# A change to a kernel

A Trainium2 kernel in raw Bass. Each change is traced through the code before it is run; then its result is given, and at the end why.

## The inputs

From the reference program:

~~~python
D_MODEL = 1024
BATCH = 1
SEQ = 256
DEPTH = 2
N_A_LAYERS = DEPTH // 2
N_B_LAYERS = DEPTH - N_A_LAYERS
SSM_EXPAND = 2
D_INNER = SSM_EXPAND * D_MODEL
SSM_HEAD_DIM = 64
SSM_HEADS = D_INNER // SSM_HEAD_DIM
SSM_GROUPS = 4
SSM_STATE = 128
CONV_WIDTH = 4
CHUNK = 256
CONV_DIM = D_INNER + 2 * SSM_GROUPS * SSM_STATE
SSM_IN_DIM = D_INNER + CONV_DIM + SSM_HEADS
MLA_HEADS = 16
QK_NOPE = 64
QK_ROPE = 32
V_HEAD = 64
Q_LORA = 384
KV_LORA = 256
ROPE_BASE = 10000.0
Q_BLOCK = 128
MLA_IN_DIM = Q_LORA + MLA_HEADS * V_HEAD
EPS = 1e-6
MIX_WIDTH = D_MODEL
ATT_WIDTH = MIX_WIDTH // 2
FOURIER_WIDTH = MIX_WIDTH - ATT_WIDTH
N_HEADS = 8
HEAD_DIM = ATT_WIDTH // (2 * N_HEADS)
V_HEAD_DIM = 2 * HEAD_DIM
N_FGROUPS = 4
FGROUP_DIM = FOURIER_WIDTH // N_FGROUPS
IN_COLS = 3 * ATT_WIDTH + FOURIER_WIDTH
D_FF = ((8 * D_MODEL + 3 * 256 - 1) // (3 * 256)) * 256
LN_EPS = 1e-5
SUBLN_EPS = 1e-5
ALPHA = (2.0 * DEPTH) ** 0.25
BETA = (8.0 * DEPTH) ** -0.25
LAMBDA_STD = 0.1
def setup_inputs(seed=0):
    out = dict(first_inputs(seed))
    for name, value in second_inputs(seed + 1).items():
        if name != "x":
            out[name + "_2"] = value
    return out
def setup_inputs(seed=0):
    import zlib
    import numpy as np
    out = dict(_drawn_inputs(seed))
    spreads = {}
    factors = {'g_pre': 4.7,
     'ssm_conv_b': 4.995,
     'ssm_g_out': 7.182,
     'kv_g_in': 8.0,
     'kv_g_latent': 8.0,
     'mla_g_q': 8.0,
     'g_final': 5.251,
     'ln_in_g_2': 5.166,
     'ln_in_b_2': 3.84,
     'lam_params_2': 2.725,
     'subln_g_2': 40.258,
     'b_f_2': 35.855,
     'ln1_g_2': 3.946,
     'ln1_b_2': 3.719,
     'ln2_g_2': 3.865,
     'ln2_b_2': 10.217}
    for name, (base, spread) in spreads.items():
        noise = np.random.default_rng([zlib.crc32(name.encode()), seed]).standard_normal(out[name].shape)
        drawn = base * np.exp(spread * noise) if base else spread * noise
        out[name] = __import__('jax').numpy.asarray(drawn.astype(out[name].dtype))
    for name, factor in factors.items():
        out[name] = (out[name] * factor).astype(out[name].dtype)
    return out
~~~

## The kernel

This version passes the check below. Parts that the changes do not touch are left out, as marked.

~~~python
import math
from contextlib import ExitStack
import numpy as np
import concourse.bass as bass
from concourse import mybir
F32 = mybir.dt.float32
F32R = mybir.dt.float32r
I32 = mybir.dt.int32
ACT = mybir.ActivationFunctionType
ALU = mybir.AluOpType
AX = mybir.AxisListType.X
P = 128
S = 256
T = S // P
D = 1024
KT = D // P
DEPTH = 2
D_INNER, SSM_HEADS, SSM_GROUPS, SSM_STATE, SSM_HD = 2048, 32, 4, 128, 64
CONV_DIM, CONV_W = D_INNER + 2 * SSM_GROUPS * SSM_STATE, 4
HPG = SSM_HEADS // SSM_GROUPS
GW = D_INNER // SSM_GROUPS
MH, NOPE, ROPE, VH = 16, 64, 32, 64
QKD = NOPE + ROPE
HR = ROPE // 2
Q_LORA, KV_LORA = 384, 256
EPS = 1e-6
NH, HD, VD = 8, 32, 64
ATT_W = 512
NG, GD = 4, 128
D_FF = 2816
# ... lines 31 to 34 left out
RAW, SPL = 3, 4
AHEAD = 3
DT_AT, CUM_AT, CB_AT = 1, 7, 9
FF_UNITS = D_FF // S
def lambda_init(layer):
    return 0.8 - 0.6 * math.exp(-0.3 * layer)
# ... lines 41 to 50 left out
    plan = [("bc", i) for i in range(4)] + [("xs", i) for i in range(8)]
# ... lines 52 to 78 left out
X_USES = score_bank_uses()
# ... lines 80 to 87 left out
NU = len(UNITS)
UNIT = {name: n for n, name in enumerate(UNITS)}
# ... lines 90 to 99 stand in the diff
    plan += [(("y", g, j), "v") for g in range(SSM_GROUPS) for j in range(2)]
    plan += [(("h1", t, b), "v") for t in range(T) for b in range(2)]
    plan += [(("ckv", 0), "v"), (("cq", 0), "v"), (("cq", 1), "v")]
    plan += [(("qk", 0), "a"), (("qk", 1), "a")]
    for h in range(MH):
# ... lines 105 to 108 left out
        plan += [(("pt", h), "v")]
    plan += [(("o", 3), "v")]
# ... lines 111 to 121 stand in the diff
    return plan
FILLS = fill_plan()
FILL = {name: n for n, (name, _) in enumerate(FILLS)}
def emptied(n):
    by = FILLS[n][1]
    return by, sum(1 for _, e in FILLS[:n + 1] if e == by)
TAB, TAB_W = {}, 0
for _name, _w in (("ident", P), ("tri", P), ("mask3", 3 * P), ("causal", 3 * P), ("dist", T * S),
                  ("cos_s", T * S), ("sin_s", T * S), ("cos_c", P), ("nsin_c", P), ("inv", HR),
                  ("q_scale", 4)):
    TAB[_name] = (TAB_W, TAB_W + _w)
# ... lines 133 to 144 stand in the diff
    with ExitStack() as ctx:
        def sb(name, shape, dt=F32):
            return ctx.enter_context(nc.sbuf_tensor(name, shape, dt))
        def sem(name):
            return ctx.enter_context(nc.semaphore(name))
# ... lines 150 to 152 left out
        ahi = sb("ahi", [P, KT, S], F32R)
        alo = sb("alo", [P, KT, S], F32R)
        bhi = sb("bhi", [P, KT, S], F32R)
        blo = sb("blo", [P, KT, S], F32R)
        res = sb("res", [P, T, D])
# ... lines 158 to 169 left out
        arena = sb("arena", [P, 13312])
        ps = ctx.enter_context(nc.psum_tensor("ps", [P, 8, 512], F32))
        G = [ps[:, i, :] for i in range(4)]
        X = [ps[:, 4 + i, :] for i in range(2)]
# ... lines 174 to 179 stand in the diff
            return vec[:, VEC[name][0] + i:VEC[name][0] + i + n]
        def rowv(name):
            return row[:, ROW[name][0]:ROW[name][1]]
        ident = const("ident")
        tri = const("tri")
        at = [0]
        def scal(n):
            at[0] += n
            assert at[0] <= 960
            return small[:, at[0] - n:at[0]]
# ... lines 190 to 204 left out
        oss = scal(2 * NH)
        ors = scal(2 * NH)
# ... lines 207 to 213 stand in the diff
        bct = arena[:, 9728:11776].rearrange("p (k c) -> p k c", k=8)
        mring = arena[:, 9728:9728 + MR * S].rearrange("p (r c) -> p r c", r=MR)
# ... lines 216 to 224 left out
        xn = arena[:, 0:2048].rearrange("p (t c) -> p t c", t=T)
# ... lines 226 to 237 left out
        ptr = arena[:, 12032:12800].rearrange("p (r c) -> p r c", r=2)
        rtmp = arena[:, 12800:13312]
# ... lines 240 to 254 stand in the diff
        ws_done, dt_t, narrow_out, krope_psum = (
            sem("ws_done"), sem("dt_t"), sem("narrow_out"), sem("krope_psum"))
        x_in = [sem(f"x_in{t}") for t in range(T)]
        ident_in, tab_in, vec_in, wf_in = sem("ident_in"), sem("tab_in"), sem("vec_in"), sem("wf_in")
        row_in, pos_in, wsm_in = sem("row_in"), sem("pos_in"), sem("wsm_in")
        w_loaded = [sem(f"w_loaded{i}") for i in range(RAW)]
        w_hi, w_lo_v, w_lo_p, w_used = sem("w_hi"), sem("w_lo_v"), sem("w_lo_p"), sem("w_used")
        par_in = [sem("par_in0"), sem("par_in1")]
        tp_full = sem("tp_full")
        tp_hi = sem("tp_hi")
        tp_v, tp_a = sem("tp_v"), sem("tp_a")
# ... lines 266 to 269 left out
        xn_done = sem("xn_done")
# ... lines 271 to 284 left out
        acc_psum, acc_read, lead_t0 = sem("acc_psum"), sem("acc_read"), sem("lead_t0")
# ... lines 286 to 290 left out
        q_rope, k_rope = sem("q_rope"), sem("k_rope")
        s_psum, s_max, p_done = sem("s_psum"), sem("s_max"), sem("p_done")
        o_psum, o_gated = sem("o_psum"), sem("o_gated")
        r_final = sem("r_final")
# ... lines 295 to 300 stand in the diff
        ln_mv, ln_rs, ln_done = sem("ln_mv"), sem("ln_rs"), sem("ln_done")
# ... lines 302 to 308 left out
            def until(self, name, ahead=AHEAD):
                while self.n < min(UNIT[name] + 1 + ahead, NU):
                    self.one(self.n)
                    self.n += 1
        def made(eng, name):
            eng.wait_ge(w_used, UNIT[name] + 1)
        def wait_emptied(eng, f):
            by, n = emptied(f)
            eng.wait_ge(tp_v if by == "v" else tp_a, n)
# ... lines 318 to 345 left out
        def _(pe):
# ... lines 347 to 404 left out
            def fill(name):
                f = FILL[name]
                if f >= 4:
                    wait_emptied(pe, f - 2)
                return bank_of(f)
            def turn_pair(name, src, c0, n=2):
                bank = fill(name)
                for k in range(n):
                    for t in range(T):
                        tr = pe.transpose(bank[:, k * S + t * P:k * S + (t + 1) * P],
                                          src[:, t, c0 + k * P:c0 + (k + 1) * P], ident)
                tr.then_inc(tp_full, 1)
# ... lines 417 to 425 left out
            def keep_busy(bank, n):
                for _ in range(n):
                    pe.matmul(bank, ones[:, :], ones[:, :].unsqueeze(1).to_broadcast([P, 4, P]),
                              start=True, stop=True)
            def narrow_turn(bank, c0):
                for t in range(T):
                    tr = pe.transpose(bank[:, c0 + t * 32:c0 + (t + 1) * 32],
                                      cumt[:, t * P:(t + 1) * P], ident[0:32, 0:32])
                return tr
# ... lines 435 to 443 stand in the diff
                bank = fill(("xs", i))
                for t in range(T):
                    for k in range(2):
                        tr = pe.transpose(bank[:, t * S + k * P:t * S + (k + 1) * P],
                                          xsf[:, i % 2, k, t * P:(t + 1) * P], ident)
                tr.then_inc(tp_full, 1)
            def group_products(g):
# ... lines 451 to 456 left out
                pe.matmul(X[g % 2][:, S:S + P], bct[:, g, P:S], bct[:, 4 + g, P:S], start=True,
                          stop=True, skip_group_check=True).then_inc(cb_psum, 1)
# ... lines 459 to 594 left out
            def half_products(name, t, b, ah, al, kts, bank, first, last):
                s_ = first_half_ready(name)
                c = slice(b * 512, (b + 1) * 512)
                for i, k in enumerate(kts):
                    rest_ready(name, (i + 1) * D)
                    wh = whi[:, s_, i * D:(i + 1) * D][:, c]
                    wl = wlo[:, s_, i * D:(i + 1) * D][:, c]
                    h_ = ah[:, k, t * P:(t + 1) * P]
                    l_ = al[:, k, t * P:(t + 1) * P]
                    pe.matmul(bank, h_, wh, start=first and i == 0, stop=False, skip_group_check=True)
                    pe.matmul(bank, h_, wl, start=False, stop=False, skip_group_check=True)
# ... lines 606 to 612 stand in the diff
                for t, b, n in order:
                    name, kts, ready = names[n]
                    if t == 0 and b == 0:
                        ready()
# ... lines 617 to 628 stand in the diff
                for n, (name, kts, ready) in enumerate(names[:whole]):
# ... lines 630 to 636 stand in the diff
                    bank = fill((*name, t, b))
                    for k in range(4):
                        c = (4 * b + k) * P
                        tr = pe.transpose(bank[:, k * P:(k + 1) * P], res[:, t, c:c + P], ident)
                    tr.then_inc(tp_full, 1)
            def y_ready(i):
                def ready():
                    wait_emptied(pe, FILL["y", i // 2, i % 2])
# ... lines 645 to 657 left out
            def turn_tile_when(name, t):
                n = 2 * name[1] + (0 if name[0] == "h" else 1)
# ... lines 660 to 666 stand in the diff
                                     i == 0, i == 1)
            for t in range(T):
                wait_emptied(pe, FILL["h1", t, 1])
                mm = tile_products(("ckv", 0), t, ahi, alo, range(KT), KT, KV_LORA, [G[t]], True, True)
# ... lines 671 to 674 left out
                else:
                    mm.then_inc(w_used, 1)
            narrow(X[0][0:32, 0:S], ahi, alo, slice(32, 64)).then_inc(ckv_psum, 1)
            cq_tile(0, 1).then_inc(w_used, 1)
            pe.wait_ge(narrow_out, 2)
            narrow_turn(X[1], 0).then_inc(krope_psum, 1)
# ... lines 681 to 835 left out
            o_half(3, 0, 1).then_inc(acc_psum, 1)
# ... lines 837 to 842 stand in the diff
                for t in range(T):
                    pe.wait_ge(acc_read, 4 * acc + 2 * (t + 1))
# ... lines 845 to 860 stand in the diff
                    if n < 32:
# ... lines 862 to 881 left out
                    for j, (a, b) in enumerate(steps):
                        mm = pe.matmul(o, a, b, start=(first and j == 0), stop=(last and j == 2),
                                       skip_group_check=True)
                    if done:
                        mm.then_inc(w_used, 1)
# ... lines 887 to 892 stand in the diff
                        pe.wait_ge(ds_max, 2 * NH * l + 2 * h)
                    for t in range(T):
                        for c in range(2):
                            n = 2 * h + c
                            rr = slice(n % 4 * HD, (n % 4 + 1) * HD)
                            mm = pe.matmul(X[c][:, t * S:(t + 1) * S],
                                           qkt[rr, n // 4, t * P:(t + 1) * P], qkt[rr, 4 + n // 4, :],
                                           start=True, stop=True, skip_group_check=True)
                            if t == T - 1:
# ... lines 902 to 928 stand in the diff
                    for k in range(T):
                        for t in range(T):
                            tr = pe.transpose(bank[:, k * S + t * P:k * S + (t + 1) * P],
                                              dar[:, h % 2, t, k * P:(k + 1) * P], ident)
                    tr.then_inc(tp_full, 1)
                def diff_pv(h):
                    wait_emptied(pe, FILL["dpt", l, h])
                    o = slice(h * VD, (h + 1) * VD)
                    for t in range(T):
                        for k in range(T):
                            mm = pe.matmul(G[2 + t][:, o],
                                           dpt[:, h % 2, k * S + t * P:k * S + (t + 1) * P],
                                           v2[:, k, o], start=(k == 0), stop=(k == T - 1),
                                           skip_group_check=True)
                    mm.then_inc(do_psum, 1)
# ... lines 944 to 947 left out
                for h in range(NH + 1):
# ... lines 949 to 958 left out
                    if h >= 1:
# ... lines 960 to 982 stand in the diff
                def gate_up(j):
                    for i in range(2):
                        if i == 0:
                            pe.wait_ge(gu_done, T * (FF_UNITS * l + max(j, 3) - (j == 2) * 2))
                        streamed(("gu", l, j, i), ahi, alo, range(4 * i, 4 * i + 4), 4, 512,
                                 [[X[0]], [X[1]]], i == 0, i == 1)
                def ff_turn(j):
                    pe.wait_ge(gu_done, T * (FF_UNITS * l + j + 1))
# ... lines 991 to 995 left out
                for j in range(2, FF_UNITS):
                    gate_up(j)
                    ff_turn(j - 1)
                    if j < FF_UNITS - 1:
                        if j == 2:
                            pe.wait_ge(acc_read, 4 * (3 + 2 * l))
                        name, kts = down(j - 2)
                        wait_emptied(pe, FILL["ff", l, j - 2])
                        streamed(name, bhi, blo, kts, 2, D, [[G[0], G[2]], [G[1], G[3]]], j == 2, False)
                def last_ready(d):
                    def ready():
                        wait_emptied(pe, FILL["ff", l, d])
                    return ready
                tail = [(*down(d), last_ready(d)) for d in range(FF_UNITS - 3, FF_UNITS)]
# ... lines 1010 to 1016 stand in the diff
            def link(ins):
                step[0] += 1
                ins.then_inc(act_step, 1)
                act.wait_ge(act_step, step[0])
            def split_one(u):
                act.wait_ge(w_loaded[u % RAW], 16 * (u // RAW + 1))
                if u >= SPL:
                    act.wait_ge(w_used, u - SPL + 1)
# ... lines 1025 to 1059 left out
            def halves_hi(name, dst, k0, gain=None, n=2, also=None):
                f = FILL[name]
                act.wait_ge(tp_full, f + 1)
                bank = bank_of(f)
                if gain is None:
                    ins = act.copy(dst[:, k0:k0 + n, :], bank[:, 0:n * S].rearrange("p (k c) -> p k c", k=n))
                else:
                    for d_, k_, g_, i_ in [(dst, k0, *gain)] + (also or []):
                        for k in range(n):
                            ins = act.activation(d_[:, k_ + k, :], bank[:, k * S:(k + 1) * S],
                                                 ACT.Identity, scale=vcol(g_, i_ + k))
                ins.then_inc(tp_hi, 1)
# ... lines 1072 to 1274 left out
            for h in range(MH):
# ... lines 1276 to 1292 left out
                if h == 7:
                    act.wait_ge(half_done, T)
                    for t in range(T):
                        part_ready(("gate", 3), t, 6)
                        act.activation(gb[:, t, 512:1024], G[2 + t], ACT.Tanh, scale=half_scale[:, t:t + 1]
                                       ).then_inc(gate_tanh, 1)
# ... lines 1299 to 1304 stand in the diff
            split.until(("vu", 0, 0), 0)
            squares(N_F, lambda t: res[:, t, :], D, lambda t: act.wait_ge(acc_read, 4 + 2 * (t + 1)),
                    lambda t: first_hi() if t == 0 else None)
            dscale = HD ** -0.5
            for l in range(DEPTH):
                if l:
                    split.until(("vu", l, 0), 0)
                    tile_hi(("h", l), 0)
# ... lines 1313 to 1326 stand in the diff
                    if i < 2:
                        for j in range(2):
                            ins = act.activation(qkt[:, 2 * i + j, :], bank[:, j * S:(j + 1) * S], ACT.Identity,
                                                 scale=const("q_scale")[:, 2 * i + j:2 * i + j + 1])
# ... lines 1331 to 1337 left out
                def probs(n):
                    act.wait_ge(ds_max, 2 * NH * l + n + 1)
                    m = nmax[:, 2 * (n % 2):2 * (n % 2) + 2]
                    h, c = n // 2, n % 2
                    for t in range(T):
                        s_ = (h * 2 + c) * T + t
                        ins = act.activation(dpr[:, h % 2, c, t, :], dsr[:, n % 2, t, :], ACT.Exp,
                                             bias=m[:, t:t + 1], scale=-1.0,
# ... lines 1346 to 1360 stand in the diff
                    if h >= 2:
                        act.wait_ge(do_psum, NH * l + h - 1)
                    act.copy(dpt[:, h % 2, :], TP[f % 2]).then_inc(tp_a, 1)
                probs(0)
                probs(1)
                for h in range(NH + 1):
                    if h + 1 < NH:
                        if h >= 1:
                            act.wait_ge(da_done, NH * l + h)
# ... lines 1370 to 1380 left out
                    if h == 5:
                        made(act, ("vu", l, 3))
                        for t in range(T):
# ... lines 1384 to 1399 stand in the diff
                    stage_split(("gu", l, j, 1))
                    made(act, ("gu", l, j, 1))
                    if j >= 2:
                        act.wait_ge(gu_done, T * (FF_UNITS * l + j - 1))
# ... lines 1404 to 1413 left out
        def _(dve):
            step = [0]
            def link(ins):
                step[0] += 1
                ins.then_inc(dve_step, 1)
                dve.wait_ge(dve_step, step[0])
# ... lines 1420 to 1442 left out
            def halves_lo(name, hi, lo, k0, gain=None, n=2, also=None):
                f = FILL[name]
                dve.wait_ge(tp_hi, HI_COUNT[f])
                bank = bank_of(f)
                if gain is None:
                    ins = dve.tensor_tensor(lo[:, k0:k0 + n, :],
                                            bank[:, 0:n * S].rearrange("p (k c) -> p k c", k=n),
                                            hi[:, k0:k0 + n, :].bitcast(F32), ALU.subtract)
                else:
                    for h_, l_, k_, g_, i_ in [(hi, lo, k0, *gain)] + (also or []):
                        for k in range(n):
                            ins = dve.scalar_tensor_tensor(
                                l_[:, k_ + k, :], bank[:, k * S:(k + 1) * S], vcol(g_, i_ + k),
                                h_[:, k_ + k, :].bitcast(F32), ALU.mult, ALU.subtract)
                ins.then_inc(tp_v, 1)
# ... lines 1458 to 1495 left out
            def trig_second():
# ... lines 1497 to 1501 left out
                for l in range(DEPTH):
# ... lines 1503 to 1510 stand in the diff
                for t in range(T):
# ... lines 1512 to 1590 left out
            def mixw(h):
                dve.wait_ge(e_done, h + 1)
                m = mring[:, h % MR, :].rearrange("p (t c) -> p t c", t=T)
                c = cbm[:, h // HPG, :].rearrange("p (b c) -> p b c", b=3)[:, 0:3:2, :]
                dve.tensor_tensor(m, m, c, ALU.mult).then_inc(m_done, 1)
# ... lines 1596 to 1606 left out
            def y_out(g):
                dve.wait_ge(y_head, (g + 1) * HPG)
                b = ((G[2], G[3]), (TP[0], TP[1]))[g % 2]
# ... lines 1610 to 1619 stand in the diff
                    y_out(p // 4 - 1)
# ... lines 1621 to 1660 left out
            def add_half(n, t, b, name, scale, dst):
                if (t, b) == (1, 1):
                    made(dve, name)
# ... lines 1664 to 1670 stand in the diff
                    f = FILL[(*name, t, b)]
                    dve.wait_ge(tp_hi, HI_COUNT[f])
                    a = (slice(None), slice(4 * b, 4 * b + 4), slice(t * P, (t + 1) * P))
                    dve.tensor_tensor(alo[a], TP[f % 2].rearrange("p (k c) -> p k c", k=4),
                                      ahi[a].bitcast(F32), ALU.subtract).then_inc(tp_v, 1)
# ... lines 1676 to 1855 left out
            centre(0, 0)
# ... lines 1857 to 1872 stand in the diff
                dve.tensor_copy(v2[:, 1, :], G[3]).then_inc(v_done, 1)
                for i in QK_ORDER[:2]:
                    split.until(("qk", l, i))
                def scores_max(n):
                    dve.wait_ge(ds_psum, 2 * NH * l + n + 1)
                    if n >= 2:
                        dve.wait_ge(dp_done, 2 * NH * l + n - 1)
# ... lines 1880 to 1885 left out
                    ins.then_inc(ds_max, 1)
                def combine(h):
                    dve.wait_ge(dp_done, 2 * NH * l + 2 * h + 2)
                    if h >= 2:
                        dve.wait_ge(tp_full, FILL["dpt", l, h - 2] + 1)
# ... lines 1891 to 1894 left out
                    for t in range(T):
                        ins = dve.scalar_tensor_tensor(dar[:, h % 2, t, :], dpr[:, h % 2, 1, t, :],
                                                       cf[:, t:t + 1], dpr[:, h % 2, 0, t, :],
# ... lines 1898 to 1908 stand in the diff
                    if h + 1 < NH:
# ... lines 1910 to 1915 left out
                    if h < NH:
# ... lines 1917 to 1922 stand in the diff
                    link(dve.tensor_tensor(
                        o_, G[2 + t].rearrange("p (h w) -> p h w", w=VD),
                        drc.rearrange("p (h c t) -> p h c t", c=2, t=T)[:, :, 0, t].unsqueeze(2).to_broadcast([P, NH, VD]), ALU.mult))
# ... lines 1926 to 1943 stand in the diff
                norm_half(acc, 0, 0, out_unit)
# ... lines 1945 to 1949 left out
                tile_lo(("hm", l), 0)
# ... lines 1951 to 1956 left out
                tile_lo(("hm", l), 1)
# ... lines 1958 to 1981 left out
                if more:
# ... lines 1983 to 1994 stand in the diff
                    norm_half(acc, 1, 1, out_unit)
# ... lines 1996 to 1999 left out
        def _(pool):
            step = [0]
            def link(ins):
                step[0] += 1
                ins.then_inc(pool_step, 1)
                pool.wait_ge(pool_step, step[0])
# ... lines 2006 to 2091 left out
HI_COUNT, _n = {}, 0
for _f, (_name, _by) in enumerate(FILLS):
    if _by == "v" and _name[0] != "pt":
        _n += 1
    HI_COUNT[_f] = _n
# ... lines 2097 to 2120 left out
def kernel(**inputs):
# ... lines 2122 to 2131 left out
        kind, i = name[0], name[-1]
        if kind in ("bc", "xs"):
# ... lines 2134 to 2164 left out
    def features(v):
        return v.reshape(-1, P).T
    cw = g["ssm_conv_w"][0].reshape(CONV_W, 24, P).transpose(2, 1, 0).reshape(P, -1)
# ... lines 2168 to 2177 stand in the diff
    wf = g["w_f_2"].transpose(2, 0, 1, 3)
    params = np.stack([g["g_final"], g["ln_in_g_2"], g["ln_in_b_2"]]
# ... lines 2180 to 2197 left out
~~~

## The check

Each version is built for the chip and then run in the instruction-level simulator with its race detector on. The run must end, and the outputs must be finite and agree with the reference within bounds. A version can fail by a data race, a semaphore race, a deadlock, NaN or inf, wrong values, a read of memory that it has not written, or a refusal by the build. The simulator fills memory that was never written with NaN and refuses most reads of bytes that still belong to an earlier tile.

## Change 1, to the kernel above

~~~diff
--- before.py
+++ after.py
@@ -90,10 +90,14 @@
 D_SPLITS = {0: ("qk", 1), 1: ("qk", 3), 2: ("vu", 2), 4: ("vu", 3), 6: ("w_o", 2)}
 def side_pieces(h):
     return (0, 12, 22, 32, 36, 40, 44)[h + 2] if h < 5 else 48
+F_ORDER = [("pq", 0), ("pq", 1), ("fy", 0), ("pq", 2), ("fy", 1), ("pq", 3), ("fy", 2), ("fy", 3)]
+F_END = {6: 2, 7: 4, 8: 6, 9: 7, 10: 8}
 def fourier_steps(h):
-    return {6: [("pq", 0), ("f", 0)], 7: [("pq", 1), ("fy", 0), ("f", 1)],
-            8: [("pq", 2), ("fy", 1), ("f", 2)],
-            9: [("pq", 3), ("fy", 2), ("f", 3), ("fy", 3)]}.get(h, [])
+    return F_ORDER[F_END.get(h - 1, 0):F_END[h]] if h in F_END else []
+def fourier_count(kind, g):
+    return F_ORDER.index((kind, g)) + 1
+def copied_count(g):
+    return sum(1 for k_, _ in F_ORDER[:fourier_count("pq", g)] if k_ == "pq")
 def fill_plan():
     plan = [(("x", j), "v") for j in range(4)]
     plan += [(("xs", i), "a") for i in range(8)]
@@ -111,11 +115,8 @@
     for l in range(DEPTH):
         plan += [(("h", l, t, b), "v") for t in range(T) for b in range(2)]
         for h in range(NH + 1):
-            for kind, g in fourier_steps(h):
-                plan += [((kind, l, g), "v" if kind == "fy" else "a")]
             if h >= 1:
                 plan += [(("dpt", l, h - 1), "a")]
-        plan += [((kind, l, g), "v" if kind == "fy" else "a") for kind, g in fourier_steps(NH + 1)]
         plan += [(("do", l, j), "v") for j in range(2)]
         plan += [(("hm", l, t, b), "v") for t in range(T) for b in range(2)]
         plan += [(("ff", l, j), "v") for j in range(FF_UNITS)]
@@ -133,12 +134,12 @@
     TAB_W += _w
 VEC, VEC_W = {}, 0
 for _name, _w in (("conv_w", 24 * CONV_W), ("conv_b", 24), ("g_pre0", KT), ("g_pre1", KT),
-                  ("g_out", 16), ("kv_g", KT), ("g_lat", 2), ("g_q", 3), ("b_f", DEPTH * 4)):
+                  ("g_out", 16), ("kv_g", KT), ("g_lat", 2), ("g_q", 3), ("b_f", DEPTH * 4),
+                  ("subln", DEPTH * 2)):
     VEC[_name] = (VEC_W, VEC_W + _w)
     VEC_W += _w
 ROW, ROW_W = {}, 0
-for _name, _w in (("a_log", 32), ("dt_bias", 32), ("d_skip", 32), ("lam", DEPTH * 4 * HD),
-                  ("subln", DEPTH * VD)):
+for _name, _w in (("a_log", 32), ("dt_bias", 32), ("d_skip", 32), ("lam", DEPTH * 4 * HD)):
     ROW[_name] = (ROW_W, ROW_W + _w)
     ROW_W += _w
 def build(nc, x, wstream, tables, vecs, rows, pos, wsmall, wf, params, out):
@@ -174,6 +175,9 @@
         TP = [ps[:, 6 + i, :] for i in range(2)]
         def bank_of(f):
             return (TP + X)[f] if f < 4 else TP[f % 2]
+        FB = [G[0], G[1], X[0], X[1]]
+        def acc_bank(n, t, b):
+            return X[t] if n in (2, 4) and b == 1 else G[2 * b + t]
         def const(name):
             return tab[:, TAB[name][0]:TAB[name][1]]
         def vcol(name, i, n=1):
@@ -207,7 +211,6 @@
         bst = scal(24)
         mv = scal(4)
         half_scale = scal(T)
-        subg = scal(DEPTH * VD)
         zb = arena[:, 0:4096].rearrange("p (t c) -> p t c", t=T)
         xsb = arena[:, 4096:8192].rearrange("p (t c) -> p t c", t=T)
         cbm = arena[:, 8192:9728].rearrange("p (g c) -> p g c", g=SSM_GROUPS)
@@ -240,15 +243,15 @@
         qkt = arena[:, 0:2048].rearrange("p (k c) -> p k c", k=8)
         v2 = arena[:, 2048:3072].rearrange("p (t c) -> p t c", t=T)
         u2 = arena[:, 3072:4096].rearrange("p (t c) -> p t c", t=T)
-        pqr = arena[:, 4096:4608]
-        ftr = arena[:, 4608:4864]
+        cw = arena[:, 4096:5120].rearrange("p (q k) -> p q k", q=2)
+        pqr = arena[:, 11776:12800].rearrange("p (r k) -> p r k", r=2)
         dpr = arena[:, 5120:7168].rearrange("p (r c t k) -> p r c t k", r=2, c=2, t=T)
         dar = arena[:, 7168:8192].rearrange("p (r t k) -> p r t k", r=2, t=T)
         dpt = arena[:, 8192:9216].rearrange("p (r k) -> p r k", r=2)
         dsr = arena[:, 9216:10240].rearrange("p (r t k) -> p r t k", r=2, t=T)
         od = arena[:, 10240:11264].rearrange("p (t c) -> p t c", t=T)
         osq = arena[:, 11264:11776]
-        wfs = arena[:, 12800:13312].rearrange("p (g c) -> p g c", g=NG)
+        wfs = arena[:, 12800:13312]
         sgr = arena[:, 0:1024].rearrange("p (r t c) -> p r t c", r=2, t=T)
         hfr = arena[:, 1024:2048].rearrange("p (r t c) -> p r t c", r=2, t=T)
         xsum = arena[:, 2048:4096].rearrange("p (t c) -> p t c", t=T)
@@ -295,6 +298,8 @@
         qk_done, v_done, u_done = (sem("qk_done"), sem("v_done"), sem("u_done"))
         ds_psum, ds_max, dp_done, da_done = sem("ds_psum"), sem("ds_max"), sem("dp_done"), sem("da_done")
         do_psum, do_ss, do_rs, do_done = sem("do_psum"), sem("do_ss"), sem("do_rs"), sem("do_done")
+        f_full, f_copied, fy_hi, fy_lo = sem("f_full"), sem("f_copied"), sem("fy_hi"), sem("fy_lo")
+        f_fold, cw_done = sem("f_fold"), sem("cw_done")
         lam_exp = sem("lam_exp")
         lam_pre = sem("lam_pre")
         lam_done = sem("lam_done")
@@ -435,9 +440,15 @@
             pe.wait_ge(const_set, 1)
             keep_busy(G[3], 7)
             pe.wait_ge(ident_in, 16)
-            pe.wait_ge(xn_done, T)
-            for j in range(4):
-                turn_pair(("x", j), xn, 2 * j * P)
+            for t in range(T):
+                pe.wait_ge(xn_done, t + 1)
+                for j in range(4):
+                    bank = bank_of(FILL["x", j])
+                    for k in range(2):
+                        tr = pe.transpose(bank[:, k * S + t * P:k * S + (t + 1) * P],
+                                          xn[:, t, (2 * j + k) * P:(2 * j + k + 1) * P], ident)
+                    if t == T - 1:
+                        tr.then_inc(tp_full, 1)
             keep_busy(G[3], 3)
             def xs_turn(i):
                 pe.wait_ge(conv_act, 2 * (4 + i) + 2)
@@ -606,7 +617,7 @@
                     mm = pe.matmul(bank, l_, wh, start=False, stop=last and i == len(kts) - 1,
                                    skip_group_check=True)
                 return mm
-            def acc_tail(names, n0, ah_of, between):
+            def acc_tail(stage, names, n0, ah_of, between):
                 last = len(names) - 1
                 order = [(0, b, n) for b in range(2) for n in range(n0, last)] + [(0, 0, last), (0, 1, last)]
                 order += [(1, b, n) for b in range(2) for n in range(n0, last + 1)]
@@ -617,12 +628,12 @@
                     if (t, b, n) in between:
                         between[t, b, n]()
                     ah, al = ah_of(n)
-                    mm = half_products(name, t, b, ah, al, kts, G[2 * b + t], n == 0, n == last)
+                    mm = half_products(name, t, b, ah, al, kts, acc_bank(stage, t, b), n == 0, n == last)
                     if t == 1 and b == 1:
                         mm.then_inc(w_used, 1)
                     elif n == last:
                         mm.then_inc(acc_psum, 1)
-            def acc_units(names, ah_of, first_wait, skew, between):
+            def acc_units(stage, names, ah_of, first_wait, skew, between):
                 first_wait()
                 whole = len(names) - skew
                 banks = [[G[0], G[2]], [G[1], G[3]]]
@@ -630,7 +641,7 @@
                     ready()
                     ah, al = ah_of(n)
                     streamed(name, ah, al, kts, 2, D, banks, n == 0, False)
-                acc_tail(names, whole, ah_of, between)
+                acc_tail(stage, names, whole, ah_of, between)
             def turn_tile(name, t, half_ready):
                 for b in range(2):
                     half_ready(b)
@@ -660,7 +671,7 @@
                 turn_tile(name, t, lambda b: pe.wait_ge(ln_done, 2 * T * n + 2 * t + b + 1))
             def h1_turn(t):
                 turn_tile(("h1",), t, lambda b: pe.wait_ge(acc_read, 2 * t + b + 1))
-            acc_units(y_units, lambda n: (bhi, blo) if n < 4 else (ahi, alo), banks_free, 2,
+            acc_units(0, y_units, lambda n: (bhi, blo) if n < 4 else (ahi, alo), banks_free, 2,
                       {(1, 1, 6): lambda: h1_turn(0)})
             def cq_tile(i, t):
                 return tile_products(("cq", i), t, ahi, alo, range(4 * i, 4 * i + 4), 4, Q_LORA, [G[2 + t]],
@@ -837,6 +848,7 @@
             o_half(3, 1, 0).then_inc(acc_psum, 1)
             o_half(1, 1, 1)
             o_half(2, 1, 1)
+            keep_busy(X[0], 2)
             turn_tile_when(("h", 0), 0)
             o_half(3, 1, 1)
             def lead_units(names, fills, banks, acc):
@@ -845,16 +857,27 @@
                     for i, name in enumerate(names):
                         if i < 2:
                             wait_emptied(pe, FILL[(*fills, t, i)])
-                        if t == 0 and i == (3 if len(names) == 4 else 1):
+                        if t == 0 and i == 3:
                             turn_tile_when(fills, 1)
                         mm = tile_products(name, t, ahi, alo, range(4 * (i % 2), 4 * (i % 2) + 4), 4, 512,
                                            [banks[i // 2][t]], i % 2 == 0, i % 2 == 1)
                         if t == T - 1:
                             mm.then_inc(w_used, 1)
-                    if t == 0:
-                        mm.then_inc(lead_t0, 1)
             for l in range(DEPTH):
-                lead_units([("vu", l, 0), ("vu", l, 1)], ("h", l), [[G[2], G[3]]], 1 + 2 * l)
+                def v_products(i, t):
+                    wait_emptied(pe, FILL["h", l, t, i])
+                    return tile_products(("vu", l, i), t, ahi, alo, range(4 * i, 4 * i + 4), 4, 512, [G[2 + t]],
+                                         i == 0, i == 1)
+                pe.wait_ge(acc_read, 4 * (1 + 2 * l) + 2)
+                v_products(0, 0)
+                keep_busy(X[0], 2)
+                turn_tile_when(("h", l), 1)
+                pe.wait_ge(wf_in, 16 * (l + 1))
+                for q, name in enumerate(("cos_c", "nsin_c")):
+                    pe.matmul(X[q], const(name), wfs, start=True, stop=True).then_inc(f_fold, 1)
+                v_products(0, 1).then_inc(w_used, 1)
+                v_products(1, 0).then_inc(lead_t0, 1)
+                v_products(1, 1).then_inc(w_used, 1)
                 turned(("qk", l, 0), ahi, alo, G[0])
                 turned(("qk", l, 2), ahi, alo, G[1])
                 def side_piece(n):
@@ -887,6 +910,7 @@
                 def diff_scores(h):
                     if h == 0:
                         pe.wait_ge(qk_done, 4 * l + 2)
+                        pe.wait_ge(cw_done, 2 * l + 2)
                     if h == NH // 2:
                         pe.wait_ge(qk_done, 4 * l + 4)
                     if h >= 1:
@@ -902,27 +926,25 @@
                                 mm.then_inc(ds_psum, 1)
                 def fourier(kind, g):
                     cs, ss = (const(n_).rearrange("p (k c) -> p k c", k=T) for n_ in ("cos_s", "sin_s"))
-                    bank = fill((kind, l, g))
+                    bank = FB[g]
                     if kind == "pq":
-                        pe.wait_ge(u_done, T * (l + 1))
+                        if g == 0:
+                            pe.wait_ge(u_done, T * (l + 1))
+                        if g == 2:
+                            pe.wait_ge(ds_max, 2 * NH * (l + 1))
                         for q, m in enumerate((cs, ss)):
                             for k in range(T):
                                 mm = pe.matmul(bank[:, q * S:(q + 1) * S],
                                                u2[:, k, g * GD:(g + 1) * GD], m[:, k, :],
                                                start=(k == 0), stop=(k == T - 1),
                                                skip_group_check=True)
-                    elif kind == "f":
-                        wait_emptied(pe, FILL["pq", l, g])
-                        pe.matmul(bank[:, 0:S], const("cos_c"), pqr[:, 0:S], start=True, stop=False,
-                                  skip_group_check=True)
-                        mm = pe.matmul(bank[:, 0:S], const("nsin_c"), pqr[:, S:2 * S], start=False,
-                                       stop=True, skip_group_check=True)
                     else:
-                        pe.wait_ge(wf_in, 16 * (l + 1))
-                        wait_emptied(pe, FILL["f", l, g])
-                        mm = pe.matmul(bank[:, 0:S], wfs[:, g, :], ftr, start=True, stop=True,
-                                       skip_group_check=True)
-                    mm.then_inc(tp_full, 1)
+                        pe.wait_ge(f_copied, NG * l + copied_count(g))
+                        for q in range(2):
+                            mm = pe.matmul(bank[:, 0:S], cw[:, q, g * GD:(g + 1) * GD],
+                                           pqr[:, g % 2, q * S:(q + 1) * S], start=(q == 0), stop=(q == 1),
+                                           skip_group_check=True)
+                    mm.then_inc(f_full, 1)
                 def diff_pt(h):
                     pe.wait_ge(da_done, NH * l + h + 1)
                     bank = fill(("dpt", l, h))
@@ -960,23 +982,34 @@
                         diff_pt(h - 1)
                     if h >= 2:
                         diff_pv(h - 2)
-                diff_pv(NH - 1)
+                def w_o_half(i, t, b):
+                    pe.wait_ge(fy_lo, NG * l + (2 if i == 2 and b == 0 else 4))
+                    mm = half_products(("w_o", l, i), t, b, bhi, blo, (2 * i, 2 * i + 1),
+                                       acc_bank(2 + 2 * l, t, b), i == 2, False)
+                    if (t, b) == (1, 1):
+                        mm.then_inc(w_used, 1)
                 for kind, g in fourier_steps(NH + 1):
                     fourier(kind, g)
-                def o_banks():
-                    pe.wait_ge(u_done, T * (l + 1))
-                    pe.wait_ge(do_ss, T * (l + 1))
+                w_o_half(2, 0, 0)
+                for kind, g in fourier_steps(NH + 2):
+                    fourier(kind, g)
+                diff_pv(NH - 1)
+                w_o_half(2, 1, 0)
+                for t in range(T):
+                    w_o_half(2, t, 1)
+                for b in range(2):
+                    for t in range(T):
+                        w_o_half(3, t, b)
                 def o_ready(i):
                     def ready():
-                        if i == 3:
+                        if i == 0:
                             pe.wait_ge(do_done, T * (l + 1))
                             for j in range(2):
                                 turn_pair(("do", l, j), od, 2 * j * P)
-                        wait_emptied(pe, FILL["fy", l, 2 * i - 3] if i >= 2 else FILL["do", l, i])
+                        wait_emptied(pe, FILL["do", l, i])
                     return ready
-                acc_units([(("w_o", l, i), (2 * i, 2 * i + 1), o_ready(i)) for i in (2, 3, 0, 1)],
-                          lambda n: (bhi, blo), o_banks, 2,
-                          {(1, 1, 3): lambda: turn_tile_when(("hm", l), 0)})
+                acc_tail(2 + 2 * l, [None] * 2 + [(("w_o", l, i), (2 * i, 2 * i + 1), o_ready(i)) for i in range(2)], 2,
+                         lambda n: (bhi, blo), {(1, 1, 3): lambda: turn_tile_when(("hm", l), 0)})
                 pe.wait_ge(ds_max, 2 * NH * (l + 1))
                 lead_units([("gu", l, j, i) for j in range(2) for i in range(2)], ("hm", l),
                            [[X[0], X[1]], [G[0], G[1]]], 2 + 2 * l)
@@ -1010,7 +1043,7 @@
                 between = {(0, 1, FF_UNITS - 3): lambda: ff_turn(FF_UNITS - 1)}
                 if l + 1 < DEPTH:
                     between[1, 1, FF_UNITS - 3] = lambda: turn_tile_when(("h", l + 1), 0)
-                acc_tail([None] * (FF_UNITS - 3) + tail, FF_UNITS - 3, lambda n: (bhi, blo), between)
+                acc_tail(3 + 2 * l, [None] * (FF_UNITS - 3) + tail, FF_UNITS - 3, lambda n: (bhi, blo), between)
         @block.scalar
         def _(act):
             step = [0]
@@ -1299,6 +1332,10 @@
                 if h in A_SPLITS:
                     split.until(A_SPLITS[h], 0)
             halves_hi(("o", 3), ahi, 6)
+            def load_wf(l):
+                act.dma_start(wfs, wf[:, l, :, :].rearrange("p g c -> p (g c)")).then_inc(wf_in, 16)
+            act.wait_ge(q_rope, 3 * T)
+            load_wf(0)
             def first_hi():
                 split.until(("vu", 0, 1), 0)
                 tile_hi(("h", 0), 0)
@@ -1313,14 +1350,14 @@
                     split.until(("vu", l, 1), 0)
                 split.until(("qk", l, 0), 0)
                 tile_hi(("h", l), 1)
+                for q in range(2):
+                    act.wait_ge(f_fold, 2 * l + q + 1)
+                    act.copy(cw[:, q, :], X[q]).then_inc(cw_done, 1)
                 if l == 0:
                     load_par(2)
                     load_par(3)
-                    act.wait_ge(q_rope, 3 * T)
                 else:
                     load_par(5)
-                    act.wait_ge(tp_full, FILL["fy", l - 1, NG - 1] + 1)
-                act.dma_start(wfs, wf[:, l, :, :]).then_inc(wf_in, 16)
                 def qk_out(i):
                     made(act, ("qk", l, i))
                     bank = G[QK_ORDER.index(i) % 2]
@@ -1346,15 +1383,14 @@
                                              accum_out=dsum[:, s_:s_ + 1])
                     ins.then_inc(dp_done, 1)
                 def fourier_out(kind, g):
-                    f = FILL[kind, l, g]
-                    act.wait_ge(tp_full, f + 1)
+                    act.wait_ge(f_full, 2 * NG * l + fourier_count(kind, g))
                     if kind == "pq":
-                        act.copy(pqr, TP[f % 2]).then_inc(tp_a, 1)
-                    elif kind == "f":
-                        act.copy(ftr, TP[f % 2][:, 0:S]).then_inc(tp_a, 1)
+                        if g >= 2:
+                            act.wait_ge(f_full, 2 * NG * l + fourier_count("fy", g - 2))
+                        act.copy(pqr[:, g % 2, :], FB[g]).then_inc(f_copied, 1)
                     else:
-                        act.activation(bhi[:, 4 + g, :], TP[f % 2][:, 0:S], ACT.Identity,
-                                       bias=vcol("b_f", 4 * l + g)).then_inc(tp_hi, 1)
+                        act.activation(bhi[:, 4 + g, :], FB[g][:, 0:S], ACT.Identity,
+                                       bias=vcol("b_f", 4 * l + g)).then_inc(fy_hi, 1)
                 def diff_pt_out(h):
                     f = FILL["dpt", l, h]
                     act.wait_ge(tp_full, f + 1)
@@ -1384,16 +1420,19 @@
                             act.copy(u2[:, t, :], G[t]).then_inc(u_done, 1)
                     if h in D_SPLITS:
                         split.until((D_SPLITS[h][0], l, D_SPLITS[h][1]))
-                for kind, g in fourier_steps(NH + 1):
-                    fourier_out(kind, g)
+                for h in (NH + 1, NH + 2):
+                    for kind, g in fourier_steps(h):
+                        fourier_out(kind, g)
+                split.until(("gu", l, 0, 0), 0)
                 for j in range(2):
-                    halves_hi(("do", l, j), bhi, 2 * j)
+                    halves_hi(("do", l, j), bhi, 2 * j, ("subln", 2 * l))
                 split.until(("gu", l, 0, 1), 0)
                 tile_hi(("hm", l), 0)
                 split.until(("gu", l, 1, 1), 0)
                 tile_hi(("hm", l), 1)
                 if l == 0:
                     load_par(4)
+                    load_wf(1)
                 def stage_split(name):
                     split.until(name, min(AHEAD, UNIT["down", l, FF_UNITS - 1] - UNIT[name]))
                 for j in range(FF_UNITS):
@@ -1503,8 +1542,8 @@
                     link(dve.tensor_scalar(lamv[:, 8 + l:9 + l], lamv[:, 5 + 2 * l:6 + 2 * l],
                                            lamv[:, 4 + 2 * l:5 + 2 * l], -lambda_init(l),
                                            ALU.subtract, ALU.add))
-                    dve.tensor_scalar(subg[:, l * VD:(l + 1) * VD], rowv("subln")[:, l * VD:(l + 1) * VD],
-                                      1.0 - lambda_init(l), None, ALU.mult)
+                    dve.tensor_scalar(vcol("subln", 2 * l, 2), vcol("subln", 2 * l, 2), 1.0 - lambda_init(l),
+                                      None, ALU.mult)
             def dt_first():
                 dve.wait_ge(row_in, 16)
                 dve.wait_ge(dt_psum, 1)
@@ -1610,10 +1649,13 @@
                 for t in range(T):
                     dve.tensor_tensor(xsb[:, t, g * GW:(g + 1) * GW], b[t], dxr[:, g % 2, t, :], ALU.add
                                       ).then_inc(y_raw, 1)
+            for h in range(4):
+                mixw(h)
             split.until(("z", 1))
             for p in range(PAIRS):
-                mixw(2 * p)
-                mixw(2 * p + 1)
+                if p >= 2:
+                    mixw(2 * p)
+                    mixw(2 * p + 1)
                 if p % 4 == INTER_AT + 1:
                     carry(p // 4)
                 if p % 4 == 0 and p >= 4:
@@ -1664,7 +1706,7 @@
                 else:
                     dve.wait_ge(acc_psum, 3 * n + 2 * t + b + 1)
                 c = slice(b * 512, (b + 1) * 512)
-                dve.scalar_tensor_tensor(dst[:, t, c], res[:, t, c], scale, G[2 * b + t], ALU.mult, ALU.add
+                dve.scalar_tensor_tensor(dst[:, t, c], res[:, t, c], scale, acc_bank(n, t, b), ALU.mult, ALU.add
                                          ).then_inc(acc_read, 1)
             def tile_lo(name, t):
                 for b in range(2):
@@ -1857,16 +1899,16 @@
             stretch(0, 0)
             gained_half(1, 0)
             tile_lo(("h", 0), 0)
-            split.until(("vu", 0, 1), 0)
             gained_half(1, 1)
             first_variance(1)
             centre(0, 1)
             stretch(0, 1)
             tile_lo(("h", 0), 1)
+            split.until(("vu", 0, 1), 0)
             dscale = HD ** -0.5
             for l in range(DEPTH):
                 split.until(("qk", l, 0), 0)
-                dve.wait_ge(lead_t0, 2 * l + 1)
+                dve.wait_ge(lead_t0, l + 1)
                 dve.tensor_copy(v2[:, 0, :], G[2]).then_inc(v_done, 1)
                 split.until(("qk", l, 2), 0)
                 made(dve, ("vu", l, 1))
@@ -1898,11 +1940,10 @@
                                                        ALU.mult, ALU.add)
                     ins.then_inc(da_done, 1)
                 def fourier_lo(g):
-                    f = FILL["fy", l, g]
-                    dve.wait_ge(tp_hi, HI_COUNT[f])
-                    dve.scalar_tensor_tensor(blo[:, 4 + g, :], TP[f % 2][:, 0:S],
-                                             vcol("b_f", 4 * l + g), bhi[:, 4 + g, :].bitcast(F32),
-                                             ALU.add, ALU.subtract).then_inc(tp_v, 1)
+                    dve.wait_ge(fy_hi, NG * l + g + 1)
+                    dve.scalar_tensor_tensor(blo[:, 4 + g, :], FB[g][:, 0:S], vcol("b_f", 4 * l + g),
+                                             bhi[:, 4 + g, :].bitcast(F32), ALU.add, ALU.subtract
+                                             ).then_inc(fy_lo, 1)
                 scores_max(0)
                 scores_max(1)
                 for h in range(NH + 1):
@@ -1917,6 +1958,8 @@
                         combine(h)
                     if h - 1 in D_SPLITS:
                         split.until((D_SPLITS[h - 1][0], l, D_SPLITS[h - 1][1]))
+                for g in (2, 3):
+                    fourier_lo(g)
                 for t in range(T):
                     dve.wait_ge(do_psum, NH * (l + 1))
                     o_ = od[:, t, :].rearrange("p (h w) -> p h w", w=VD)
@@ -1926,18 +1969,16 @@
                     link(dve.tensor_tensor(osq, od[:, t, :], od[:, t, :], ALU.mult))
                     dve.tensor_reduce(oss[:, NH * t:NH * t + NH], osq.rearrange("p (h w) -> p h w", w=VD),
                                       AX, ALU.add).then_inc(do_ss, 1)
-                    fourier_lo(2 + t)
-                for t in range(T):
+                for t in range(T):
+                    if t == 1:
+                        split.until(("gu", l, 0, 0), 0)
                     o_ = od[:, t, :].rearrange("p (h w) -> p h w", w=VD)
-                    sg = subg[:, l * VD:(l + 1) * VD].unsqueeze(1).to_broadcast([P, NH, VD])
                     dve.wait_ge(do_rs, T * l + t + 1)
-                    link(dve.tensor_tensor(
+                    dve.tensor_tensor(
                         o_, o_, ors[:, NH * t:NH * t + NH].unsqueeze(2).to_broadcast([P, NH, VD]),
-                        ALU.mult))
-                    dve.tensor_tensor(o_, o_, sg, ALU.mult).then_inc(do_done, 1)
+                        ALU.mult).then_inc(do_done, 1)
                 for j in range(2):
-                    halves_lo(("do", l, j), bhi, blo, 2 * j)
-                split.until(("w_o", l, 1), 0)
+                    halves_lo(("do", l, j), bhi, blo, 2 * j, ("subln", 2 * l))
                 split.until(("gu", l, 0, 1), 0)
                 n, acc, out_unit = 1 + 2 * l, 2 + 2 * l, ("w_o", l, 1)
                 params_ready(n + 1)
@@ -1983,12 +2024,12 @@
                     stretch(n, 0)
                     norm_half(acc, 1, 0, out_unit)
                     tile_lo(("h", l + 1), 0)
-                    split.until(("vu", l + 1, 1), 0)
                     norm_half(acc, 1, 1, out_unit)
                     variance(n, 1, LN_EPS)
                     centre(n, 1)
                     stretch(n, 1)
                     tile_lo(("h", l + 1), 1)
+                    split.until(("vu", l + 1, 1), 0)
                 else:
                     stretch(n, 0)
                     norm_half(acc, 1, 0, out_unit)
@@ -2168,10 +2209,11 @@
     vecs = np.concatenate(
         [cw, features(g["ssm_conv_b"][0]), features(g["g_pre"][0]), features(g["g_pre"][1]),
          features(g["ssm_g_out"][0]), features(g["kv_g_in"]), features(g["kv_g_latent"]),
-         features(g["mla_g_q"][0]), features(g["b_f_2"].reshape(-1))], 1)
+         features(g["mla_g_q"][0]), features(g["b_f_2"].reshape(-1)),
+         features(np.tile(g["subln_g_2"], (1, 4)).reshape(-1))], 1)
     rows = np.concatenate(
         [g["ssm_A_log"].reshape(-1), g["ssm_dt_bias"].reshape(-1), g["ssm_D"].reshape(-1),
-         g["lam_params_2"].reshape(-1), g["subln_g_2"].reshape(-1)])[None]
+         g["lam_params_2"].reshape(-1)])[None]
     wsmall = np.concatenate(
         [tiles(w_in, 0, 8, D_INNER + CONV_DIM, 32).reshape(P, 8, 32),
          tiles(g["kv_w_down"], 0, 8, KV_LORA, 32).reshape(P, 8, 32)], 2)
~~~

### Trace

1. Hunks in order.
   - `F_ORDER`, `F_END`, `fourier_count`, `copied_count`: a new Fourier schedule, steps 6 to 10.
   - `fill_plan`: pq, f and fy leave the TP ring.
   - `VEC` gains `subln` (4 columns); `ROW` loses it; `subg` goes.
   - `FB` = G0, G1, X0, X1; `acc_bank` sends stages 2 and 4, b=1, to X[t].
   - Arena: `cw` 4096:5120, `pqr` 11776:12800 in two slots, `wfs` flat. Six new semaphores.
   - x turns run per t.
   - `acc_tail` and `acc_units` take a stage.
   - `keep_busy(X[0], 2)`; new `v_products`; `f_fold` matmuls into X; `lead_t0` once per layer.
   - w_o units 2 and 3 are done by halves before the tail.
   - ACT: `load_wf`, cw copies, `fourier_out`, gained do halves, a gu split.
   - DVE: in-place subln scale, four early `mixw`, moved splits, `fourier_lo` waits, no `sg` multiply.
   - Host: subln is tiled into `vecs`.

2. Steps by hand. h=6 gives `F_ORDER[0:2]` = pq0, pq1; h=7 fy0, pq2; h=8 fy1, pq3; h=9 fy2; h=10 fy3. PE and ACT both run NH+1=9 and NH+2=10 after the loop, so each step is issued once per layer. `f_full` rises 8 per layer, matching `2 * NG * l`. `fourier_count("fy", 0)`=3 and `("fy", 1)`=5. `copied_count(g)`=g+1, and ACT copies in order 0,1,2,3.

3. Can `pqr` be overwritten too soon? pq2 goes to slot 0 after `f_full` ≥ 8l+3, which is fy0 complete; pq3 goes to slot 1 after 8l+5, fy1 complete. In layer 1, pq0 follows ACT's own layer-0 wait for fy3. fy g waits `f_copied` ≥ 4l+g+1 before it reads the slot and overwrites its bank. Both directions are ordered.

4. Banks of pq. G0 and G1 held u; `u_done` ≥ 2(l+1) comes after both ACT copies. X0 and X1 held scores; pq2 waits `ds_max` ≥ 16(l+1). Is there a cycle? That wait needs DVE `scores_max(15)`, which needs `dp_done` ≥ 16l+14, i.e. probs(13), and the last scores issued. probs(12) and (13) belong to ACT's h=5, whose needs from PE lie in earlier trips. The place of `diff_scores` in PE's loop is left out; whether it is called with h or h+1, head 7 is issued by trip 7. If it stands before the Fourier steps there is no cycle.

5. Folding order. `pe.matmul(X[q], const(name), wfs)` gives cos_c.T @ wf. The old path computed wf.T @ (cos_c.T @ P), which needs cos_c @ wf as stationary operand. These agree because a DFT cosine or sine matrix is symmetric. The fy matmul then gives cw.T @ pqr summed over q with start at q=0 and stop at q=1. The fold's output is 512 fp32 columns, one bank, and all operands are SBUF. The algebra holds.

6. X at the fold. In layer 1, X held gate and up results; `ff_turn(10)` waited `gu_done` for all eleven units. In layer 0 the MLA scores were consumed before the final o products. ACT copies X[q] after `f_fold` ≥ 2l+q+1, and `diff_scores(0)` waits `cw_done` ≥ 2l+2 before X is overwritten. That wait also orders cw before every fy matmul. `keep_busy(X[0], 2)` precedes the fold on PE.

7. `wfs` lifetime. Layer 0 loads after `q_rope` ≥ 3T, the same wait as before, earlier on ACT. `rtmp` shares 12800:13312; its users are left out. Layer 1 loads after ACT has passed `f_fold` ≥ 2, so both layer-0 readers are finished; the FF buffers printed end at arena 4096. PE waits `wf_in` ≥ 16(l+1).

8. `v_products` order: (0,0), (0,1) increments vu0; (1,0) increments `lead_t0`; (1,1) increments vu1. DVE waits `lead_t0` ≥ l+1 for G2 and `made` vu1 for G3. Is G3 free in layer 1 when only `acc_read` ≥ 14 was waited? (0,1) first waits the emptying of tile h,1,0; DVE reaches `tile_lo` 1 only after `norm_half(acc, 1, 1, ...)`, which reads G3. For layer 0 `gained_half(1, 1)` takes that place. The ordering is indirect but complete.

9. Moved vu1 split on DVE. PE turns tile 1 after `v_products(0, 0)`, needing vu0 only; vu1 is needed after tile 1 empties, and DVE then splits it. A cycle arises only if DVE had not split vu0 by then. The DVE lines where that would stand are left out; ACT does split vu0 before tile 0. This stays a small risk. Other printed waits on `lead_t0` do not exist.

10. w_o halves. `w_o_half(2,0,0)` writes G0 after `fy_lo` ≥ 4l+2; DVE counts that after both its read and ACT's `fy_hi`. (2,1,0) writes G1, also covered. The b=1 halves write X0 and X1 after `fy_lo` ≥ 4l+4. The wait of 2 needs `fourier_lo(1)` in DVE's h=8, and fy3 is issued after it, with DVE then at `for g in (2, 3)`. No cycle. kts (4,5) read bhi/blo of g 0,1; unit 3 reads 6,7. w_o2 was split at D_SPLITS 1; `gu,0,0` on ACT needs w_o2 used at (2,1,1), which waits on nothing ACT does later.

11. Tail: names[2], names[3] are w_o0 and w_o1; `first` is false, stop falls at n=3, `acc_psum` rises three times, `w_used` rises at (1,1) for each. `add_half` reads the same `acc_bank(n, t, b)`. `lead_units` for hm writes X[t] and G[t] after `acc_read` ≥ 4·acc+2(t+1); those are exactly tile t's two banks. DVE's reads of G2, G3 are no longer crossed by the output product.

12. subln. `np.tile(..., (1, 4))` gives 256 values per layer, two columns of 128, each value at p mod 64, matching two 64-wide heads per 128 columns. `vcol("subln", 2l+k)` picks the right layer. DVE scales it once in place, long before ACT reads behind `do_done` and `tp_full`. Does DVE wait `vec_in` before the scaling? The head of `trig_second` is left out; DVE's gained x halves use `vcol` too.

13. x turns: f 0 to 3 are TP0, TP1, X0, X1, four distinct banks, signalled in order j=0..3 at t=1. HI_COUNT and emptied counts are recomputed; fy's former `tp_hi` and `tp_v` increments left with its fills.

14. Early `mixw(0..3)` before z1's split: p=0 and 1 skip, so each head is mixed once. It needs `e_done` ≥ 4 without z1; ring depth MR and ACT's order are left out, a second unseen risk.

15. Weighing: no printed line gives a failure. The remaining doubts are progress on DVE (steps 9, 14) and the `vec_in` order. The riskiest new access is the X-bank accumulation of w_o, closed by `pe.wait_ge(fy_lo, NG * l + (2 if i == 2 and b == 0 else 4))`. The forecast is a pass.

Verdict before the run: it passes the check (chance of passing: 79 in 100).

### Result

The version passed the check. It also gave the right result on a Trainium2 chip.

## Why change 1 passed

A near version deadlocked:

~~~text
DeadlockException: Deadlock detected!
simulate(): machine quiescent with 60 timeline(s) still parked — deadlock:
  core 0 I-4584: parked on SemWait { wait: SyncWait { sync_type: semaphore, id: 117, ant_name: Some("w_lo_v"), wait_mode: sem_ge_imm, wait_value: Some(93), wait_reg: None }, receive_overhead_ns: 29 }
  core 0 I-4603: parked on DeviceAc
~~~

From that version to this one:

~~~diff
--- before.py
+++ after.py
@@ -1909,5 +1909,5 @@
             for l in range(DEPTH):
                 split.until(("qk", l, 0), 0)
-                dve.wait_ge(lead_t0, 2 * l + 1)
+                dve.wait_ge(lead_t0, l + 1)
                 dve.tensor_copy(v2[:, 0, :], G[2]).then_inc(v_done, 1)
                 split.until(("qk", l, 2), 0)
~~~

The place where this could most easily have broken is a counter whose increments halved. `lead_units` used to end its first tile with `if t == 0: mm.then_inc(lead_t0, 1)`. It ran twice per layer (vu and hm), so DVE waited for `2 * l + 1`. The change drops that increment, and `v_products(1, 0).then_inc(lead_t0, 1)` is the only printed one left. That gives one per layer, 2 over both layers. `dve.wait_ge(lead_t0, l + 1)` asks for 1 and then 2, each met exactly when G2 holds that layer's v tile 0.

The near version kept `2 * l + 1`. Layer 0 asks for 1 and passes. Layer 1 asks for 3, while the count ends at 2, so DVE stops before its copy of G[2] and before its later weight splits. The message shows an instruction parked on `w_lo_v` at 93, which fits low halves that DVE no longer makes. That the parked instruction is a PE matmul is likely; the message does not name its engine or the DVE wait itself. The deciding rule, that a wait above the total number of increments never passes, comes from the code; the message confirms the deadlock.

The trace in hindsight. The forecast was right. Step 8 decided it: one `lead_t0` increment per layer against a wait of `l + 1`, though it did not set out the old count of two per layer, and step 15 named the w_o accumulation in X as the riskiest place instead. Steps 9, 12 and 14 rested on left-out lines (DVE's vu0 split, the `vec_in` wait, ring depth and ACT's order), as did step 4 on the place of `diff_scores`, step 7 on the users of `rtmp`, and step 10 on the unit order and on where `fourier_lo(1)` stands. The pass settles these doubts for this program in the simulator; the chip result was also right.

To carry over. When a change removes a shared helper's semaphore increment or moves it to one caller, count the increments per layer again and compute every wait on that semaphore for the last layer as well as the first, since the first can pass with the old formula.
